# A change to a kernel

A Trainium2 kernel in raw Bass. Each change is traced through the code before it is run; then its result is given, and at the end why.

## The inputs

From the reference program:

~~~python
D_MODEL = 1024
BATCH = 1
SEQ = 256
DEPTH = 2
RMS_EPS = 1e-6
MASK_VALUE = -1e30
LB_FLOOR = 1e-20
ATT_DK = 64
ATT_HEADS = D_MODEL // (2 * ATT_DK)
ATT_DV = 2 * ATT_DK
ATT_QK_WIDTH = ATT_HEADS * 2 * ATT_DK
ATT_V_WIDTH = ATT_HEADS * ATT_DV
ATT_BLOCK = 128
POOL_WINDOWS = (2, 4, 8, 16)
POOL_GROUPS = 4
POOL_WIDTH = D_MODEL
POOL_GW = POOL_WIDTH // POOL_GROUPS
HGRN_DK = 128
HGRN_DV = 128
HGRN_HEADS = D_MODEL // HGRN_DV
HGRN_K_WIDTH = HGRN_HEADS * HGRN_DK
HGRN_V_WIDTH = HGRN_HEADS * HGRN_DV
HGRN_CHUNK = 64
N_BRANCHES = 3
IN_SIZES = (ATT_QK_WIDTH, ATT_QK_WIDTH, ATT_V_WIDTH, POOL_WIDTH,
            HGRN_K_WIDTH, HGRN_K_WIDTH, HGRN_V_WIDTH, HGRN_V_WIDTH, N_BRANCHES * D_MODEL)
IN_COLS = sum(IN_SIZES)
PEER_HEADS = 8
PEER_DQ = 256
PEER_DHALF = PEER_DQ // 2
PEER_NKEYS = 128
PEER_NEXPERTS = PEER_NKEYS * PEER_NKEYS
PEER_TOPK = 16
PEER_TOKEN_BLOCK = 128
kernel_name = "hybrid_diffattn_pool_hgrn2_peer_adaln"
_drawn_inputs = setup_inputs
def setup_inputs(seed: int = 0) -> dict:
    key = jax.random.key(seed)
    ks = jax.random.split(key, 19)
    D = D_MODEL
    def nrm(k, shape, scale):
        return jax.random.normal(k, shape, jnp.float32) * scale
    return {
        "x": nrm(ks[0], (BATCH, SEQ, D), 1.0),
        "c": nrm(ks[1], (BATCH, D), 1.0),
        "ada_w": nrm(ks[2], (DEPTH, D, 6 * D), 0.5 * D ** -0.5),
        "ada_b": nrm(ks[3], (DEPTH, 6 * D), 0.02),
        "norm_mix_g": 1.0 + nrm(ks[4], (DEPTH, D), 0.05),
        "w_in": nrm(ks[5], (DEPTH, D, IN_COLS), D ** -0.5),
        "diff_lambda": nrm(ks[6], (DEPTH, 4, ATT_DK), 0.1),
        "diff_subln_g": 1.0 + nrm(ks[7], (DEPTH, ATT_DV), 0.05),
        "pool_w": nrm(ks[8], (DEPTH, POOL_GROUPS, POOL_GW, POOL_GW), POOL_GW ** -0.5),
        "pool_scale": 1.0 + nrm(ks[9], (DEPTH, POOL_WIDTH), 0.05),
        "hgrn_lower_bounds": 1.0 + nrm(ks[10], (DEPTH, HGRN_K_WIDTH), 0.1),
        "hgrn_norm_g": 1.0 + nrm(ks[11], (DEPTH, HGRN_DV), 0.05),
        "w_out": nrm(ks[12], (DEPTH, D, D), D ** -0.5),
        "norm_ffn_g": 1.0 + nrm(ks[13], (DEPTH, D), 0.05),
        "peer_w_query": nrm(ks[14], (DEPTH, D, PEER_HEADS * PEER_DQ), D ** -0.5),
        "peer_sub_keys": nrm(ks[15], (DEPTH, 2, PEER_NKEYS, PEER_DHALF), PEER_DHALF ** -0.5),
        "peer_u": nrm(ks[16], (DEPTH, PEER_NEXPERTS, D), D ** -0.5),
        "peer_v": nrm(ks[17], (DEPTH, PEER_NEXPERTS, D), 1.0),
        "final_g": 1.0 + nrm(ks[18], (D,), 0.05),
    }
def setup_inputs(seed=0):
    import zlib
    import numpy as np
    out = dict(_drawn_inputs(seed))
    spreads = {}
    factors = {'hgrn_lower_bounds': 26.098}
    for name, (base, spread) in spreads.items():
        noise = np.random.default_rng([zlib.crc32(name.encode()), seed]).standard_normal(out[name].shape)
        drawn = base * np.exp(spread * noise) if base else spread * noise
        out[name] = __import__('jax').numpy.asarray(drawn.astype(out[name].dtype))
    for name, factor in factors.items():
        out[name] = (out[name] * factor).astype(out[name].dtype)
    return out
~~~

## The kernel

This version passes the check below. Parts that the changes do not touch are left out, as marked.

~~~python
import math
from contextlib import ExitStack
import concourse.bass as bass
from concourse import mybir
F32 = mybir.dt.float32
U32 = mybir.dt.uint32
U8 = mybir.dt.uint8
I32 = mybir.dt.int32
ALU = mybir.AluOpType
ACT = mybir.ActivationFunctionType
AX = mybir.AxisListType.X
P = 128
D = 1024
T = 256
NT = T // P
DEPTH = 2
KC = D // P
HEADS = 8
PAIRS = HEADS // 2
SECT = 11
# ... lines 21 to 24 left out
EPS = 1e-6
# ... lines 26 to 29 left out
GROUP = 4
GROUPS = TOPK // GROUP
HGROUPS = NT * GROUPS
LGROUPS = HEADS * HGROUPS
CH = 256
ADA_CHUNKS = 2 * D // CH
BLOCKS = (3, 2)
BLOCK0 = (0, 3 * HEADS)
BIG = 2.0 ** 32
LN_BIG = 32 * math.log(2.0)
B_Z = (0, 1, 2)
# ... lines 41 to 46 stand in the diff
def lambda_init(layer):
    return 0.8 - 0.6 * math.exp(-0.3 * layer)
def mixed(l):
    return (HEADS + 1) * l + 1
def dotted(l):
    return (LGROUPS + 1) * l + 1
def summed(l):
    return (LGROUPS + 4) * l + 4
class Chain:
    def __init__(self, eng, sem):
        self.eng, self.sem, self.base, self.n = eng, sem, 0, 0
# ... lines 58 to 60 left out
    def sync(self):
        self.eng.wait_ge(self.sem, self.base + self.n)
def build(nc, x, c, ada_w, ada_b, norm_mix_g, w_in, diff_lambda, diff_subln_g, pool_w, pool_scale,
          hgrn_lower_bounds, hgrn_norm_g, w_out, norm_ffn_g, peer_w_query, peer_sub_keys,
          peer_u, peer_v, final_g, out):
    with ExitStack() as ctx:
        def sb(name, shape, dt=F32):
            return ctx.enter_context(nc.sbuf_tensor(name, shape, dt))
        def sem(name):
            return ctx.enter_context(nc.semaphore(name))
        PS = ctx.enter_context(nc.psum_tensor("PS", [P, 8, 512], F32))
        def bank(b):
            return PS[:, b, :]
        xs = sb("xs", [P, NT, D])
        tok = sb("tok", [P, NT, D])
        hT = sb("hT", [P, KC, T])
        ada = sb("ada", [P, 6, D])
# ... lines 78 to 82 left out
        wo_sb = wbuf[0][:, 0:KC * D].rearrange("p (k n) -> p k n", k=KC)
# ... lines 84 to 86 left out
        ringv = [r[:].rearrange("p (k n) -> p k n", k=KC) for r in ring]
# ... lines 88 to 93 left out
        M = sb("M", [P, 2 * MSZ])
# ... lines 95 to 106 left out
        qT = M[:, 2048:2560].rearrange("p (a t) -> p a t", a=2)
        keys_raw = M[:, 2560:2816].rearrange("p (a d) -> p a d", a=2)
        keysT = M[:, 2816:3072].rearrange("p (a d) -> p a d", a=2)
# ... lines 110 to 125 left out
        ident = sb("ident", [P, P])
# ... lines 127 to 134 left out
        mhalf = sb("mhalf", [P, 4])
# ... lines 136 to 151 left out
        ms = sb("ms", [P, 4])
        rsb = sb("rsb", [P, 4])
        rs = sb("rs", [P, 4])
# ... lines 155 to 170 left out
        s_small, s_keys, s_wo, s_pw = sem("s_small"), sem("s_keys"), sem("s_wo"), sem("s_pw")
        s_w = [sem("s_w0"), sem("s_w1")]
        s_r = [sem(f"s_r{j}") for j in range(4)]
# ... lines 174 to 182 left out
        s_vc = sem("s_vc")
# ... lines 184 to 188 left out
        s_chunk = sem("s_chunk")
# ... lines 190 to 193 left out
        s_ms, s_rs = sem("s_ms"), sem("s_rs")
        s_tok = sem("s_tok")
        s_tp = sem("s_tp")
        s_hTa, s_hTd = sem("s_hTa"), sem("s_hTd")
        s_z, s_zev = sem("s_z"), sem("s_zev")
        s_F, s_ln = sem("s_F"), sem("s_ln")
        s_sc, s_mx, s_exp = sem("s_sc"), sem("s_mx"), sem("s_exp")
        s_D, s_E, s_X = sem("s_D"), sem("s_E"), sem("s_X")
        s_A, s_atp, s_at, s_avp = sem("s_A"), sem("s_atp"), sem("s_at"), sem("s_avp")
        s_lv, s_AH, s_op = sem("s_lv"), sem("s_AH"), sem("s_op")
# ... lines 204 to 209 stand in the diff
        s_dot, s_gel, s_diag, s_vacc = sem("s_dot"), sem("s_gel"), sem("s_diag"), sem("s_vacc")
        s_peer = sem("s_peer")
        s_fin = sem("s_fin")
        w_in_v = [w_in[l].rearrange("(k p) (s n) -> k p s n", p=P, s=SECT) for l in range(DEPTH)]
        ada_w_v = [ada_w[l].rearrange("(k p) n -> p k n", p=P) for l in range(DEPTH)]
# ... lines 215 to 220 stand in the diff
            return (jm * BLOCKS[l] + p) % 2
        def block_cols(m, p):
            return m * CH if p == 2 else m * (2 * CH) + (2 * D + p * CH)
# ... lines 224 to 227 left out
        def _(sp):
            sp.dma_start(rows24[0:8, :], c.rearrange("o (k n) -> (o k) n", k=8)).then_inc(s_par, 16)
            sp.dma_start(rows24[8:24, :], hgrn_lower_bounds.rearrange("l (k n) -> (l k) n", k=8)
                         ).then_inc(s_par, 16)
            def load_small(l):
                sp.dma_start(lamr[:], brow(diff_lambda[l].rearrange("a n -> (a n)"), 256)).then_inc(s_small, 16)
                sp.dma_start(subg[:], brow(diff_subln_g[l], P)).then_inc(s_small, 16)
                sp.dma_start(ng[:], brow(hgrn_norm_g[l], P)).then_inc(s_small, 16)
            adaf = ada[:].rearrange("p a n -> p (a n)")
            def load_bias_row(l, lo, hi):
                sp.dma_start(adaf[0:1, lo:hi], ada_b[l:l + 1, lo:hi]).then_inc(s_bias, 16)
            def load_gain(v):
                sp.dma_start(gain, brow(v, D)).then_inc(s_gain, 16)
            def load_first(i):
                sp.dma_start(firstv[i % 4], ada_w_v[0][:, :, i * CH:(i + 1) * CH]).then_inc(s_r[i % 4], 16)
            def load_wq(l, h, j):
                sp.dma_start(ringv[j], wq_v[l][:, :, bass.ds(h * CH, CH)]).then_inc(s_r[j], 16)
            for i in range(4):
                load_first(i)
            sp.dma_start(adaf[:, 0:2 * D], brow(ada_b[0, 0:2 * D], 2 * D)).then_inc(s_bias, 16)
            for i in range(4, ADA_CHUNKS):
                sp.wait_ge(s_chunk, i - 3)
                load_first(i)
                if i == 4:
                    load_gain(norm_mix_g[0])
                    sp.dma_start(xs[:], x[0].rearrange("(t p) d -> p t d", p=P)).then_inc(s_x, 16)
# ... lines 254 to 261 stand in the diff
                                 ).then_inc(s_pw, 16)
                    sp.dma_start(psc[:].rearrange("p a n -> p (a n)"),
                                 pool_scale[l:l + 1, bass.ds(g * T, T)].to_broadcast([P, T])).then_inc(s_pw, 16)
                def load_blocks(m, first=False):
                    for p in range(BLOCKS[l]):
                        b = m * BLOCKS[l] + (BLOCK0[l] + p)
                        layer = l + 1 if p == 2 else l
                        cols = m * CH if p == 2 else m * (2 * CH) + (2 * D + p * CH)
                        for s in range(2):
                            if not (first and l == 0 and p == 0):
# ... lines 272 to 284 stand in the diff
                    sp.wait_ge(s_tok, 1)
                    load_bias_row(1, 0, 2 * D)
                load_blocks(0, True)
                with sp.Fori(1, PAIRS) as g:
                    for j in range(2):
                        sp.wait_ge(s_z, UNITS * HEADS * l + (g * 2 + (j - 1)) * UNITS)
                        load_w(g * 2 + j, j)
                        load_blocks(g * 2 + (j - 1))
                    sp.wait_ge(s_mix, g * 2 + mixed(l))
                    load_pool(g)
                sp.wait_ge(s_z, UNITS * (HEADS * l + 7))
                sp.dma_start(wo_sb, w_out[l].rearrange("(k p) n -> p k n", p=P)).then_inc(s_wo, 16)
# ... lines 297 to 305 stand in the diff
                    load_small(l + 1)
                with sp.Fori(1, HEADS) as h:
                    sp.wait_ge(s_chunk, h + (ADA_CHUNKS + HEADS * l))
                    load_wq(l, h, 0)
            sp.wait_ge(s_fin, 1)
            sp.dma_start(out[0].rearrange("(t p) d -> p t d", p=P), tok[:]).then_inc(s_out, 16)
            sp.wait_ge(s_out, 16)
        @block.gpsimd
        def _(pool):
            pc = Chain(pool, s_pc)
# ... lines 316 to 330 left out
            for i in range(LEVELS):
# ... lines 332 to 337 left out
                pc.sync()
                last = nc.gpsimd.affine_select(out=v, in_=v, compare_op=ALU.is_ge, fill=0.0, base=m - 1,
                                               pattern=[[0, 2], [2 * m, nb], [0, m]], channel_multiplier=-1)
                if i < LEVELS - 1:
                    pc(last)
            last.then_inc(s_const, 1)
            pool.wait_ge(s_cstv, 1)
            for a in (0, 256):
                n = 256 if a == 0 else 128
# ... lines 347 to 363 stand in the diff
                    o = part[block_part(l, jm, p)]
                    for s in range(2):
                        w = braw[:, s]
                        pool.wait_ge(s_b[s], b * 16 + 16)
                        pc(tt(w, w, cact[:, 4 * s:4 * s + 4].unsqueeze(2).to_broadcast([P, 4, CH]), ALU.mult))
                        pc.sync()
                        pc(tt(w[:, 0:2], w[:, 0:2], w[:, 2:4], ALU.add))
                        pc.sync()
                        if s == 0:
                            if not (first and l == 0):
                                pool.wait_ge(s_pused, b - 1)
                            tt(o, w[:, 0], w[:, 1], ALU.add).then_inc(s_bused, 1)
                        else:
# ... lines 377 to 379 left out
                            tt(o, o, w[:, 0], ALU.add).then_inc(s_bused, 1)
# ... lines 381 to 393 left out
                start = pc.n
                with pool.Fori(0, PAIRS - 1) as g:
                    pc.base, pc.n = g * (2 + 10 * BLOCKS[l]) + start, 0
                    step(g * 2, 0, True)
                    step(g * 2 + 1, 1, True)
                assert pc.n == 2 + 10 * BLOCKS[l]
# ... lines 400 to 406 stand in the diff
                        pool.wait_ge(s_route, h * NT + (2 * HEADS * l + t + 1))
                    if l or gi or not isinstance(h, int) or h:
                        pool.wait_ge(s_dot, h * HGROUPS + (dotted(l) + gi - 1))
                    apart(pool)
                    for s in range(GROUP):
                        k = q * GROUP + s
# ... lines 413 to 415 left out
                def gather_v(h, gi):
                    t, q = gi // GROUPS, gi % GROUPS
                    pool.wait_ge(s_vacc, h * HGROUPS + (summed(l) + gi - 1))
# ... lines 419 to 424 left out
                def head(h, more):
                    for gi in range(HGROUPS):
                        if gi + 1 < HGROUPS:
                            gather_u(h, gi + 1)
                        elif more:
# ... lines 430 to 435 left out
            rsqrt(NR * DEPTH, NT, D)
        @block.scalar
        def _(act):
# ... lines 439 to 453 stand in the diff
                def evac(n, j, u, g=None):
                    b = bank(B_Z[u % 3])
                    unit_ready(n, u)
                    if u == 0:
                        nc.scalar.mul(qk[j][:, 0, :], b[:, 0:T], 0.125)
                        nc.scalar.activation(qk[j][:, 1, :], b[:, T:2 * T], ACT.Copy).then_inc(s_zev, 1)
                    elif u == 1:
                        nc.scalar.activation(hq[j], b[:, 0:T], ACT.Copy)
                        nc.scalar.activation(e3[j][:, 0:2, :].rearrange("p a t -> p (a t)"), b, ACT.Exp, scale=-1.0)
                        nc.scalar.activation(e3[j][:, 2, :], b[:, T:2 * T], ACT.Exp).then_inc(s_zev, 1)
                    elif u == 2:
                        nc.scalar.activation(pb[:, j, 16:16 + T], b[:, 0:T], ACT.Copy).then_inc(s_zev, 1)
                    elif u in (3, 4):
                        nc.scalar.activation(vg[j][:, u - 3].rearrange("p a n -> p (a n)"), b[:, 0:256], ACT.Copy)
                        nc.scalar.activation(e4[j][:, u - 3, 0:3].rearrange("p a n -> p (a n)"), b[:, 128:512],
                                             ACT.Exp, scale=-1.0).then_inc(s_zev, 1)
                    else:
                        bv = b.rearrange("p (t a n) -> p t a n", t=2, a=2)
                        nc.scalar.activation(av[j], bv[:, :, 0, :], ACT.Copy)
                        nc.scalar.activation(e4[j][:, :, 3, :], bv[:, :, 1, :], ACT.Exp, scale=-1.0).then_inc(s_zev, 1)
                def step(n, m, jm, g):
                    jn = 1 - jm
                    act.wait_ge(s_F, m + (H0 + 1))
                    nc.scalar.activation(XD[:, 3, :], XD[:, 0, :], ACT.Ln).then_inc(s_ln, 1)
                    if n is not None:
                        if not (isinstance(n, int) and n < 2 and l == 0):
                            act.wait_ge(s_mix, n + (mixed(l) - 1))
                        evac(n, jn, 0)
                    act.wait_ge(s_mx, m + (H0 + 1))
# ... lines 483 to 489 left out
                    act.wait_ge(s_D, m + (H0 + 1))
                    xf = XD.rearrange("p l t -> p (l t)")
                    nc.scalar.activation(xf, xf, ACT.Exp).then_inc(s_E, 1)
                    if n is not None:
# ... lines 494 to 497 left out
                        for u in range(3, UNITS):
                            evac(n, jn, u)
                if l:
                    act.wait_ge(s_mix, mixed(l) - 1)
                for u in range(UNITS):
                    evac(0, 0, u)
                with act.Fori(0, PAIRS - 1) as g:
                    step(g * 2 + 1, g * 2, 0, g)
# ... lines 506 to 516 stand in the diff
                def route_exp(h, t):
                    act.wait_ge(s_rmx, h * NT + (2 * HEADS * l + t + 1))
                    nc.scalar.activation(ge[:], ts[:], ACT.Exp, bias=rmx[:, 0:1],
                                         accum_out=rmx[:, 1:2]).then_inc(s_rexp, 1)
                def head(h, more):
                    for gi in range(HGROUPS):
                        act.wait_ge(s_dot, h * HGROUPS + (dotted(l) + gi + 1))
                        nc.scalar.activation(gel[gi % 2][:], dots[gi % 2][:], ACT.Gelu).then_inc(s_gel, 1)
                        if gi == 2:
                            route_exp(h, 1)
                            if more:
# ... lines 528 to 534 stand in the diff
                head(HEADS - 1, False)
        @block.tensor
        def _(pe):
            mm = nc.tensor.matmul
            pe.wait_ge(s_const, 1)
            pe.wait_ge(s_par, 32)
            nc.tensor.transpose(bank(B_Q)[:, 0:24], rows24[:], ident[0:24, 0:24]).then_inc(s_colps, 1)
            pe.wait_ge(s_cb, 1)
            for n in range(ADA_CHUNKS):
                pe.wait_ge(s_r[n % 4], 16 * (n // 4 + 1))
                if n >= 2:
                    pe.wait_ge(s_adaadd, n - 1)
                for k in range(KC):
# ... lines 548 to 569 stand in the diff
                        pe.wait_ge(s_w[j], (n - j) * (64) + (64 * H0 + 128))
                    if not (isinstance(n, int) and n == 0 and u < 3):
                        pe.wait_ge(s_zev, (n + H0) * UNITS + (u - 2))
                    elif l:
                        pe.wait_ge(s_zev, H0 * UNITS)
                    if u < 3:
                        for i, s in enumerate(((AQ, AK), (HQ, HF), (PP,))[u]):
                            for k in range(KC):
                                ins = mm(b[:, i * T:(i + 1) * T], wz[j][:, k, s, :], hT[:, k, :],
                                         start=(k == 0), stop=(k == KC - 1))
                    elif u in (3, 4):
                        t = u - 3
                        for k in range(KC):
                            ins = mm(b, hT[:, k, t * P:(t + 1) * P], wz[j][:, k, HI:ZP + 1, :],
                                     start=(k == 0), stop=(k == KC - 1))
                    else:
                        for t in range(NT):
                            for k in range(KC):
# ... lines 588 to 593 stand in the diff
                    def block_total(p, dst):
                        pe.wait_ge(s_part, m * BLOCKS[l] + (BLOCK0[l] + p + 1))
                        mm(dst, ones[:], part[block_part(l, jm, p)], start=True, stop=True).then_inc(s_pused, 1)
# ... lines 597 to 602 stand in the diff
                    for a, b in enumerate((B_S0, B_S1)):
                        r = slice(64 * a, 64 * a + 64)
                        mm(bank(b)[:, 0:256], qk[jm][r, 0, P:T], qk[jm][r, 1, :], start=True, stop=True)
                        i = mm(bank(b)[:, 256:384], qk[jm][r, 0, 0:P], qk[jm][r, 1, 0:P], start=True, stop=True)
# ... lines 607 to 623 left out
                    i.then_inc(s_lv, 1)
# ... lines 625 to 644 left out
                    if jm == 1:
                        pe.wait_ge(s_pooled, g + (PAIRS * l + 1))
                        pe.wait_ge(s_pw, g * 32 + (32 * PAIRS * l + 32))
                        for t in range(NT):
                            for hf in range(2):
                                i = mm(bank(B_LA)[:, t * T:(t + 1) * T], pooled[:, hf, t * P:(t + 1) * P],
                                       pwt[:, hf, :], start=(hf == 0), stop=(hf == 1))
                        i.then_inc(s_y, 1)
                    proj(5)
                for u in range(UNITS):
                    project(0, 0, u)
                with pe.Fori(0, PAIRS - 1) as g:
                    step(g * 2 + 1, g * 2, 0, g)
# ... lines 658 to 681 stand in the diff
                        for k in range(KC):
                            i = mm(bank(B_Q)[:, a * T:(a + 1) * T], ringv[0][:, k, a * P:(a + 1) * P], hT[:, k, :],
                                   start=(k == 0), stop=(k == KC - 1))
# ... lines 685 to 692 stand in the diff
                            i = mm(bank(B_SC)[:, o:o + P], qT[:, a, t * P:(t + 1) * P], keysT[:, a, :],
                                   start=True, stop=True)
                    i.then_inc(s_psc, 1)
                def expert_sum(h, gi, last=False):
                    t = gi // GROUPS
                    pe.wait_ge(s_diag, h * HGROUPS + (LGROUPS * l + gi + 1))
                    pe.wait_ge(s_v[gi % 2], h * (16 * HGROUPS * GROUP // 2)
                               + 64 * (LGROUPS // 2 * l + gi // 2 + 1))
                    for s in range(GROUP):
                        for hf in range(2):
                            i = mm(bank(B_ACC + 2 * t + hf), diag[:, gi % 2, s, :],
                                   vbuf[:, gi % 2, s, hf * 512:(hf + 1) * 512], start=False,
                                   stop=(last and s == GROUP - 1), skip_group_check=True)
                    i.then_inc(s_vacc, 1)
                def head(h, more):
                    for gi in range(HGROUPS):
                        if more and gi == 3:
                            key_scores(h + 1)
# ... lines 711 to 723 stand in the diff
        @block.vector
        def _(dve):
            v = nc.vector
# ... lines 727 to 733 left out
            def dot(o, a, b, acc):
                return v.tensor_tensor_reduce(out=o, in0=a, in1=b, scale=1.0, scalar=0.0, op0=ALU.mult,
                                              op1=ALU.add, accum_out=acc)
# ... lines 737 to 772 left out
            copy(cb, cact[:].unsqueeze(2).to_broadcast([P, KC, P])).then_inc(s_cb, 1)
# ... lines 774 to 780 left out
            ch(sts(oml[:], lbp[:], -1.0, 1.0, ALU.mult, ALU.add))
            ch.sync()
            ch(v.tensor_tensor(dlt[:], lbm[:], lbp[:], ALU.subtract))
            def add_ada(r, b, col0):
                dve.wait_ge(s_chunk, r + 1)
                a = ada[:].rearrange("p a n -> p (a n)")[:, bass.ds(col0, CH)]
                v.tensor_tensor(a, bank(b)[:, 0:CH], a, ALU.add).then_inc(s_adaadd, 1)
# ... lines 788 to 811 stand in the diff
            for l in range(DEPTH):
                H0 = HEADS * l
                dve.wait_ge(s_small, 48 * (l + 1))
                ch(dot(lamr[:, 0:64], lamr[:, 0:64], lamr[:, 64:128], small[:, 24:25]))
                dot(lamr[:, 128:192], lamr[:, 128:192], lamr[:, 192:256], small[:, 25:26]).then_inc(s_lamd, 1)
# ... lines 817 to 824 stand in the diff
                    ch(copy(ada[:].rearrange("p a n -> p (a n)")[:, bass.ds(block_cols(h, p), CH)], src))
                def forget(h, j):
                    dve.wait_ge(s_zev, h * UNITS + (H0 * UNITS + 2))
                    e = e3[j].rearrange("p a t -> p (a t)")
                    ch(sts(e, e, 1.0, None, ALU.add, ALU.bypass))
# ... lines 830 to 832 left out
                    ch(sts(XD[:, 2, :], e3[j][:, 1, :], oml[:, l, bass.ds(h, 1)], lbm[:, l, bass.ds(h, 1)], ALU.mult, ALU.add))
# ... lines 834 to 838 left out
                    stt(XD[:, 0, :], XD[:, 1, :], 1.0, XD[:, 2, :], ALU.add, ALU.mult).then_inc(s_F, 1)
                def step(h, j, g, more=True):
                    one = H0 + 1
                    mg = tok[:, :, bass.ds(h * P, P)]
                    if j == 1:
                        dve.wait_ge(s_zev, h * UNITS + (H0 * UNITS + 3))
# ... lines 845 to 899 left out
                    copy(AT.rearrange("p b q -> p (b q)"), bank(B_S0)[:, 0:384]).then_inc(s_at, 1)
                    dve.wait_ge(s_lv, h + one)
# ... lines 902 to 919 left out
                    dve.wait_ge(s_zev, h * UNITS + (H0 * UNITS + 6))
# ... lines 921 to 936 left out
                    ch(copy(osb[:, 0:2, :].rearrange("p a n -> p (a n)"), bank(B_S1)[:, 0:T]))
                    block_out(h, 0, bank(B_S1)[:, 256:512])
                    if more:
# ... lines 940 to 945 stand in the diff
                        if i < 3:
# ... lines 947 to 955 stand in the diff
                    for t in range(2):
                        ch(stt(osb[:, 2 + t, :], osb[:, 2 + t, :], rs[:, 2 + t:3 + t], gr[:, t, :], ALU.mult, ALU.mult))
                    ch.sync()
                    i = v.tensor_tensor(mg, mg, osb[:, 2:4, :], ALU.add)
                    if j == 1:
# ... lines 961 to 963 left out
                        ch(v.tensor_tensor(sp2, bank(B_LA).rearrange("p (t n) -> p t n", t=2), sp2, ALU.mult))
                        ch.sync()
                        mp = tok[:, :, bass.ds(g * T, T)]
                        i = v.tensor_tensor(mp, mp, sp2, ALU.add)
                    i.then_inc(s_mix, 1)
# ... lines 969 to 973 left out
                    step(g * 2 + 1, 1, g)
                assert ch.n == MIX_CHAIN[l], ch.n
# ... lines 976 to 995 stand in the diff
                    ch.sync()
                    apart(dve)
                    ch(v.max_index(ids, vals, src))
                def top16(vals, ids, src, scratch, freed=None):
# ... lines 1000 to 1003 left out
                        ch.sync()
                    else:
# ... lines 1006 to 1013 stand in the diff
                          h + (HEADS * l + 1) if t == 1 and a == 1 else None)
                def route_pairs(h, t):
# ... lines 1016 to 1018 left out
                    ch(v.tensor_tensor(cv, sv[:, 0, :].unsqueeze(2).to_broadcast([P, TOPK, TOPK]),
                                       sv[:, 1, :].unsqueeze(1).to_broadcast([P, TOPK, TOPK]), ALU.add))
# ... lines 1021 to 1023 left out
                    sts(rmx[:, 0:1], ts[:, 0:1], -1.0, None, ALU.mult, ALU.bypass).then_inc(s_rmx, 1)
# ... lines 1025 to 1038 left out
                def route_end(h, t, first=False):
                    if not first:
                        dve.wait_ge(s_vacc, h * HGROUPS + (summed(l) + (t - 1) * GROUPS))
                    sts(idx[t][:], idfl[:], float(NEXP * l), None, ALU.add, ALU.bypass).then_inc(s_route, 1)
                    dve.wait_ge(s_rexp, h * NT + (2 * HEADS * l + t + 1))
# ... lines 1044 to 1046 left out
                def dot_group(h, gi):
                    t = gi // GROUPS
                    dve.wait_ge(s_u[gi % 2], h * (16 * HGROUPS * GROUP // 2) + 64 * (LGROUPS // 2 * l + gi // 2 + 1))
# ... lines 1050 to 1054 left out
                    i.then_inc(s_dot, 1)
                def diag_group(h, gi):
                    t, q = gi // GROUPS, gi % GROUPS
                    dve.wait_ge(s_gel, h * HGROUPS + (LGROUPS * l + gi + 1))
                    dve.wait_ge(s_vacc, h * HGROUPS + (summed(l) + gi - 1))
# ... lines 1060 to 1066 left out
                def head(h, more):
                    for gi in range(HGROUPS):
# ... lines 1069 to 1071 left out
                        if t == 0 or more:
                            if q == 0:
                                route_half(nh, nt, 0)
                            elif q == 1:
                                route_half(nh, nt, 1)
                            elif q == 2:
                                route_pairs(nh, nt)
# ... lines 1079 to 1086 stand in the diff
                with dve.Fori(0, HEADS - 1) as h:
                    ch.base, ch.n = h * PEER_CHAIN + start, 0
                    head(h, True)
# ... lines 1090 to 1092 left out
                dve.wait_ge(s_vacc, summed(l) + LGROUPS)
                for t in range(NT):
                    for hf in range(2):
                        c0 = hf * 512
# ... lines 1097 to 1099 left out
                v.tensor_tensor(xs[:, 1, :], xs[:, 1, :], tok[:, 1, :], ALU.add).then_inc(s_peer, 1)
# ... lines 1101 to 1103 left out
            dot(tok[:, 1, :], xs[:, 1, :], xs[:, 1, :], ms[:, 1:2]).then_inc(s_ms, 1)
            dve.wait_ge(s_rs, NR * DEPTH + 1)
            ch(stt(tok[:, 0, :], xs[:, 0, :], rs[:, 0:1], gain, ALU.mult, ALU.mult))
            stt(tok[:, 1, :], xs[:, 1, :], rs[:, 1:2], gain, ALU.mult, ALU.mult).then_inc(s_fin, 1)
# ... lines 1108 to 1123 left out
~~~

## The check

Each version is built for the chip and then run in the instruction-level simulator with its race detector on. The run must end, and the outputs must be finite and agree with the reference within bounds. A version can fail by a data race, a semaphore race, a deadlock, NaN or inf, wrong values, a read of memory that it has not written, or a refusal by the build. The simulator fills memory that was never written with NaN and refuses most reads of bytes that still belong to an earlier tile.

## Change 1, to the kernel above

~~~diff
--- before.py
+++ after.py
@@ -41,6 +41,9 @@
 B_S0, B_S1, B_LA, B_LB, B_O = 3, 4, 5, 6, 7
 B_Q, B_SC, B_ADA = 0, 1, (2, 3)
 B_ACC = 4
+B_WO = ((0, 1), (2, B_LB))
+B_KEYS = B_S1
+B_H = ((B_S0, B_LA), (B_S1, B_O))
 UNITS = 6
 MIX_CHAIN = tuple(150 + 2 * n for n in BLOCKS)
 PEER_CHAIN = 99
@@ -204,6 +207,8 @@
         s_pooled, s_y = sem("s_pooled"), sem("s_y")
         s_mix = sem("s_mix")
         s_wod = sem("s_wod")
+        s_q0, s_q0ev = sem("s_q0"), sem("s_q0ev")
+        s_psc0 = sem("s_psc0")
         s_kt, s_kte = sem("s_kt"), sem("s_kte")
         s_qev, s_psc, s_scfree = sem("s_qev"), sem("s_psc"), sem("s_scfree")
         s_rmx, s_rexp, s_route = sem("s_rmx"), sem("s_rexp"), sem("s_route")
@@ -215,6 +220,7 @@
         wq_v = [peer_w_query[l].rearrange("(k p) n -> p k n", p=P) for l in range(DEPTH)]
         u_rows = peer_u.rearrange("l e d -> (l e) d")
         v_rows = peer_v.rearrange("l e d -> (l e) d")
+        WTAIL = range(-(-2 * GROUP * D // (SECT * P)), KC)
         def brow(v, n):
             return v.rearrange("(o n) -> o n", o=1).to_broadcast([P, n])
         def block_part(l, jm, p):
@@ -254,8 +260,8 @@
             load_small(0)
             load_bias_row(0, 2 * D, 6 * D)
             for l in range(DEPTH):
-                def load_w(h, j):
-                    for k in range(KC):
+                def load_w(h, j, chunks=range(KC)):
+                    for k in chunks:
                         sp.dma_start(wz[j][:, k], w_in_v[l][k][:, :, bass.ds(h * P, P)]).then_inc(s_w[j], 16)
                 def load_pool(g):
                     sp.dma_start(pwt[:], pool_w[l, bass.ds(g, 1), :, :].rearrange("o (h p) d -> p (o h) d", p=P)
@@ -272,13 +278,19 @@
                                 sp.wait_ge(s_bused, b * 2 + (s - 1))
                             sp.dma_start(braw[:, s], ada_w_v[layer][:, 4 * s:4 * s + 4, bass.ds(cols, CH)]
                                          ).then_inc(s_b[s], 16)
-                if l:
+                if l == 0:
+                    load_w(0, 0)
+                    sp.wait_ge(s_chunk, ADA_CHUNKS)
+                    load_w(1, 1)
+                else:
+                    load_w(0, 0, WTAIL)
+                    load_w(1, 1, WTAIL)
+                    sp.wait_ge(s_dot, dotted(l - 1) + LGROUPS)
+                    load_w(0, 0, range(WTAIL[0]))
+                    sp.wait_ge(s_vacc, summed(l - 1) + LGROUPS)
+                    load_w(1, 1, range(WTAIL[0]))
                     sp.wait_ge(s_peer, l)
                     load_bias_row(l, 2 * D, 6 * D)
-                load_w(0, 0)
-                if l == 0:
-                    sp.wait_ge(s_chunk, ADA_CHUNKS)
-                load_w(1, 1)
                 load_pool(0)
                 sp.wait_ge(s_gused, 2 * l + 1)
                 if l == 0:
@@ -297,9 +309,10 @@
                 load_blocks(HEADS - 1)
                 sp.wait_ge(s_bused, 2 * (BLOCK0[l] + HEADS * BLOCKS[l]))
                 load_gain(norm_ffn_g[l])
-                sp.wait_ge(s_mix, mixed(l) + HEADS)
+                sp.wait_ge(s_mix, mixed(l) + HEADS - 1)
+                sp.dma_start(keys_raw, peer_sub_keys[l].rearrange("a k d -> k a d")).then_inc(s_keys, 16)
+                sp.wait_ge(s_lv, HEADS * (l + 1))
                 load_wq(l, 0, 0)
-                sp.dma_start(keys_raw, peer_sub_keys[l].rearrange("a k d -> k a d")).then_inc(s_keys, 16)
                 sp.wait_ge(s_gused, 2 * l + 2)
                 load_gain(norm_mix_g[l + 1] if l + 1 < DEPTH else final_g)
                 if l + 1 < DEPTH:
@@ -347,17 +360,17 @@
                 off = 0 if a == 0 else 128
                 nc.gpsimd.affine_select(out=nd[:, a:a + n], in_=nd[:, a:a + n], compare_op=ALU.is_ge, fill=MASKED,
                                         base=P - off, pattern=[[-1, n]], channel_multiplier=1).then_inc(s_const, 1)
-            def rsqrt(k, n, width):
+            def rsqrt(k, n, width, c=0):
                 pool.wait_ge(s_ms, k + 1)
                 apart(pool)
-                pc(nc.gpsimd.tensor_scalar(rsb[:, 0:n], ms[:, 0:n], 1.0 / width, EPS, ALU.mult, ALU.add))
+                pc(nc.gpsimd.tensor_scalar(rsb[:, c:c + n], ms[:, c:c + n], 1.0 / width, EPS, ALU.mult, ALU.add))
                 pc.sync()
-                nc.gpsimd.tensor_tensor(rs[:, 0:n], rsb[:, 0:n], mhalf[:, 0:n], ALU.pow).then_inc(s_rs, 1)
-            NR = HEADS + 2
+                nc.gpsimd.tensor_tensor(rs[:, c:c + n], rsb[:, c:c + n], mhalf[:, 0:n], ALU.pow).then_inc(s_rs, 1)
+            NR = HEADS + 3
             for l in range(DEPTH):
                 rsqrt(NR * l, NT, D)
                 pool.wait_ge(s_bias, 16 * (3 + l))
-                pool.wait_ge(s_tok, 2 * l + 1)
+                pool.wait_ge(s_tok, 3 * l + 1)
                 tt = nc.gpsimd.tensor_tensor
                 def block_sums(m, jm, p, first=False):
                     b = m * BLOCKS[l] + (BLOCK0[l] + p)
@@ -400,7 +413,8 @@
                 pc.base, pc.n = 0, start + (PAIRS - 1) * pc.n
                 step(HEADS - 2, 0, True)
                 step(HEADS - 1, 1, False)
-                rsqrt(NR * l + HEADS + 1, NT, D)
+                for t in range(NT):
+                    rsqrt(NR * l + HEADS + 1 + t, 1, D, t)
                 def gather_u(h, gi):
                     t, q = gi // GROUPS, gi % GROUPS
                     if q == 0:
@@ -439,15 +453,15 @@
             act.wait_ge(s_pcol, 1)
             nc.scalar.activation(small[:, 0:8], col[:, 0:8], ACT.Exp, scale=-1.0)
             nc.scalar.activation(lbp[:].rearrange("p a n -> p (a n)"), small[:, 8:24], ACT.Exp).then_inc(s_pexp, 1)
-            def evac_hT(n):
-                for b in range(2):
-                    act.wait_ge(s_tp, 4 * n + b + 1)
-                    nc.scalar.activation(hT[:, 2 * b:2 * b + 2, :].rearrange("p k t -> p (k t)"), bank(b),
-                                         ACT.Copy).then_inc(s_hTa, 1)
+            def evac_hT(l, n, b):
+                act.wait_ge(s_tp, 12 * l + 4 * n + b + 1)
+                nc.scalar.activation(hT[:, 2 * b:2 * b + 2, :].rearrange("p k t -> p (k t)"), bank(b),
+                                     ACT.Copy).then_inc(s_hTa, 1)
             for l in range(DEPTH):
                 act.wait_ge(s_lamd, l + 1)
                 nc.scalar.activation(small[:, 26:28], small[:, 24:26], ACT.Exp).then_inc(s_lame, 1)
-                evac_hT(3 * l)
+                for b in range(2):
+                    evac_hT(l, 0, b)
                 H0 = HEADS * l
                 def unit_ready(n, u):
                     act.wait_ge(s_z, (n + H0) * UNITS + (u + 1))
@@ -506,11 +520,25 @@
                     step(g * 2 + 2, g * 2 + 1, 1, g)
                 step(HEADS - 1, HEADS - 2, 0, PAIRS - 1)
                 step(None, HEADS - 1, 1, PAIRS - 1)
-                evac_hT(3 * l + 1)
+                for b in range(3):
+                    evac_hT(l, 1, b)
                 act.wait_ge(s_kt, l + 1)
-                nc.scalar.activation(keysT.rearrange("p a d -> p (a d)"), bank(B_SC)[:, 0:256],
+                nc.scalar.activation(keysT.rearrange("p a d -> p (a d)"), bank(B_KEYS)[:, 0:256],
                                      ACT.Copy).then_inc(s_kte, 1)
-                evac_hT(3 * l + 2)
+                evac_hT(l, 1, 3)
+                for t in range(NT):
+                    for i in range(2):
+                        act.wait_ge(s_tp, 12 * l + 8 + 2 * t + i + 1)
+                        nc.scalar.activation(hT[:, 4 * i:4 * i + 4, t * P:(t + 1) * P],
+                                             bank(B_H[t][i]).rearrange("p (k n) -> p k n", k=4), ACT.Copy
+                                             ).then_inc(s_hTa, 1)
+                    if t == 0:
+                        act.wait_ge(s_q0, l + 1)
+                    else:
+                        act.wait_ge(s_chunk, ADA_CHUNKS + HEADS * l + 1)
+                    nc.scalar.activation(qT[:, :, t * P:(t + 1) * P],
+                                         bank(2 * t)[:, 0:2 * P].rearrange("p (a n) -> p a n", a=2), ACT.Copy
+                                         ).then_inc(s_q0ev if t == 0 else s_qev, 1)
                 def q_evac(h):
                     act.wait_ge(s_chunk, h + (ADA_CHUNKS + HEADS * l + 1))
                     nc.scalar.activation(qT.rearrange("p a t -> p (a t)"), bank(B_Q), ACT.Copy).then_inc(s_qev, 1)
@@ -528,7 +556,6 @@
                                 q_evac(h + 1)
                         if gi == GROUPS + 2 and more:
                             route_exp(h + 1, 0)
-                q_evac(0)
                 route_exp(0, 0)
                 with act.Fori(0, HEADS - 1) as h:
                     head(h, True)
@@ -548,22 +575,20 @@
                     i = mm(bank(B_ADA[n % 2])[:, 0:CH], cb[:, k, :], firstv[n % 4][:, k, :],
                            start=(k == 0), stop=(k == KC - 1))
                 i.then_inc(s_chunk, 1)
-            def transpose_tok():
-                for b in range(4):
-                    for k in (2 * b, 2 * b + 1):
-                        for t in range(NT):
-                            o = (k % 2) * T + t * P
-                            i = nc.tensor.transpose(bank(b)[:, o:o + P], tok[:, t, k * P:(k + 1) * P], ident[:])
-                    i.then_inc(s_tp, 1)
-            def hT_ready(n):
-                pe.wait_ge(s_hTa, 2 * (n + 1))
-                pe.wait_ge(s_hTd, 2 * (n + 1))
-            NR = HEADS + 2
+            def transpose_tok(b):
+                for k in (2 * b, 2 * b + 1):
+                    for t in range(NT):
+                        o = (k % 2) * T + t * P
+                        i = nc.tensor.transpose(bank(b)[:, o:o + P], tok[:, t, k * P:(k + 1) * P], ident[:])
+                i.then_inc(s_tp, 1)
+            NR = HEADS + 3
             for l in range(DEPTH):
                 H0 = HEADS * l
-                pe.wait_ge(s_tok, 2 * l + 1)
-                transpose_tok()
-                hT_ready(3 * l)
+                pe.wait_ge(s_tok, 3 * l + 1)
+                for b in range(4):
+                    transpose_tok(b)
+                pe.wait_ge(s_hTa, 10 * l + 2)
+                pe.wait_ge(s_hTd, 2 * l + 2)
                 def project(n, j, u):
                     b = bank(B_Z[u % 3])
                     if u == 0:
@@ -588,6 +613,11 @@
                                 ins = mm(b[:, t * 256:(t + 1) * 256], hT[:, k, t * P:(t + 1) * P],
                                          wz[j][:, k, AV:ZR + 1:ZR - AV, :], start=(k == 0), stop=(k == KC - 1))
                     ins.then_inc(s_z, 1)
+                def out_proj(t, hf, chunks):
+                    for k in chunks:
+                        i = mm(bank(B_WO[t][hf]), hT[:, k, t * P:(t + 1) * P], wo_sb[:, k, hf * 512:(hf + 1) * 512],
+                               start=(k == 0), stop=(k == KC - 1))
+                    return i
                 def step(n, m, jm, g):
                     jn = 1 - jm
                     one = H0 + 1
@@ -597,6 +627,16 @@
                     def proj(u):
                         if n is not None:
                             project(n, jn, u)
+                        elif u == 0:
+                            pe.wait_ge(s_zev, UNITS * (H0 + HEADS))
+                            pe.wait_ge(s_mix, mixed(l) + HEADS - 2)
+                            for b in range(3):
+                                transpose_tok(b)
+                        elif u in (2, 3, 4):
+                            if u == 2:
+                                pe.wait_ge(s_hTa, 10 * l + 5)
+                                pe.wait_ge(s_wo, 16 * (l + 1))
+                            out_proj((u - 2) // 2, (u - 2) % 2, range(KC - 2))
                     proj(0)
                     pe.wait_ge(s_ms, m + (NR * l + 1))
                     pe.wait_ge(s_zev, (m + H0) * UNITS + 1)
@@ -658,24 +698,42 @@
                     step(g * 2 + 2, g * 2 + 1, 1, g)
                 step(HEADS - 1, HEADS - 2, 0, PAIRS - 1)
                 step(None, HEADS - 1, 1, PAIRS - 1)
+                pe.wait_ge(s_ms, NR * l + HEADS + 1)
+                pe.wait_ge(s_keys, 16 * (l + 1))
+                for a in range(2):
+                    i = nc.tensor.transpose(bank(B_KEYS)[:, a * P:(a + 1) * P], keys_raw[:, a, :], ident[:])
+                i.then_inc(s_kt, 1)
+                out_proj(1, 1, range(KC - 2))
                 pe.wait_ge(s_mix, mixed(l) + HEADS)
-                transpose_tok()
-                hT_ready(3 * l + 1)
-                pe.wait_ge(s_wo, 16 * (l + 1))
+                transpose_tok(3)
+                pe.wait_ge(s_hTa, 10 * l + 6)
                 for t in range(NT):
                     for hf in range(2):
+                        i = out_proj(t, hf, (KC - 2, KC - 1))
+                    i.then_inc(s_wod, 1)
+                for t in range(NT):
+                    pe.wait_ge(s_tok, 3 * l + 2 + t)
+                    if t == 1:
+                        pe.wait_ge(s_kte, l + 1)
+                    for k in range(KC):
+                        i = nc.tensor.transpose(bank(B_H[t][k // 4])[:, k % 4 * P:(k % 4 + 1) * P],
+                                                tok[:, t, k * P:(k + 1) * P], ident[:])
+                        if k % 4 == 3:
+                            i.then_inc(s_tp, 1)
+                    pe.wait_ge(s_hTa, 10 * l + 8 + 2 * t)
+                    if t == 0:
+                        pe.wait_ge(s_r[0], 16 * (ADA_CHUNKS // 4 + HEADS * l + 1))
+                    for a in range(2):
                         for k in range(KC):
-                            i = mm(bank(B_ACC + 2 * t + hf), hT[:, k, t * P:(t + 1) * P],
-                                   wo_sb[:, k, hf * 512:(hf + 1) * 512], start=(k == 0), stop=(k == KC - 1))
-                    i.then_inc(s_wod, 1)
-                pe.wait_ge(s_keys, 16 * (l + 1))
-                for a in range(2):
-                    i = nc.tensor.transpose(bank(B_SC)[:, a * P:(a + 1) * P], keys_raw[:, a, :], ident[:])
-                i.then_inc(s_kt, 1)
-                pe.wait_ge(s_kte, l + 1)
-                pe.wait_ge(s_tok, 2 * l + 2)
-                transpose_tok()
-                hT_ready(3 * l + 2)
+                            i = mm(bank(2 * t)[:, a * P:(a + 1) * P], ringv[0][:, k, a * P:(a + 1) * P],
+                                   hT[:, k, t * P:(t + 1) * P], start=(k == 0), stop=(k == KC - 1))
+                    i.then_inc(s_q0 if t == 0 else s_chunk, 1)
+                    if t == 0:
+                        pe.wait_ge(s_q0ev, l + 1)
+                        pe.wait_ge(s_kte, l + 1)
+                        for a in range(2):
+                            i = mm(bank(B_SC)[:, a * P:(a + 1) * P], qT[:, a, 0:P], keysT[:, a, :], start=True, stop=True)
+                        i.then_inc(s_psc0, 1)
                 def queries(h):
                     pe.wait_ge(s_r[0], h * 16 + 16 * (ADA_CHUNKS // 4 + HEADS * l + 1))
                     for a in range(2):
@@ -685,8 +743,7 @@
                     i.then_inc(s_chunk, 1)
                 def key_scores(h):
                     pe.wait_ge(s_qev, h + (HEADS * l + 1))
-                    if not (isinstance(h, int) and h == 0 and l == 0):
-                        pe.wait_ge(s_scfree, h + HEADS * l)
+                    pe.wait_ge(s_scfree, h + HEADS * l)
                     for t in range(NT):
                         for a in range(2):
                             o = (t * 2 + a) * P
@@ -711,13 +768,16 @@
                         expert_sum(h, gi, not more and gi % GROUPS == GROUPS - 1)
                         if more and gi == 2:
                             queries(h + 1)
-                queries(0)
-                key_scores(0)
                 pe.wait_ge(s_cb, l + 2)
                 for b in range(4):
                     i = mm(bank(B_ACC + b), diag[:, 1, GROUP - 1, :], hT[:, 0:2, :], start=True, stop=False,
                            skip_group_check=True)
                     i.then_inc(s_vacc, 1)
+                pe.wait_ge(s_qev, HEADS * l + 1)
+                pe.wait_ge(s_rmx, 2 * HEADS * l + 1)
+                for a in range(2):
+                    i = mm(bank(B_SC)[:, (2 + a) * P:(3 + a) * P], qT[:, a, P:T], keysT[:, a, :], start=True, stop=True)
+                i.then_inc(s_psc, 1)
                 with pe.Fori(0, HEADS - 1) as h:
                     head(h, True)
                 head(HEADS - 1, False)
@@ -788,24 +848,31 @@
             dve.wait_ge(s_bias, 16)
             for i in range(ADA_CHUNKS):
                 add_ada(i, B_ADA[i % 2], i * CH)
-            def normed(n, k, sh, sc):
+            def fold_gain(n, sc):
                 dve.wait_ge(s_gain, 16 * (n + 1))
                 ch.sync()
                 stt(ada[:, sc, :], ada[:, sc, :], 1.0, gain, ALU.add, ALU.mult).then_inc(s_gused, 1)
-                ch(dot(tok[:, 0, :], xs[:, 0, :], xs[:, 0, :], ms[:, 0:1]))
-                dot(tok[:, 1, :], xs[:, 1, :], xs[:, 1, :], ms[:, 1:2]).then_inc(s_ms, 1)
+            def normed(n, k, sh, sc, tiles):
+                for t in tiles:
+                    i = dot(tok[:, t, :], xs[:, t, :], xs[:, t, :], ms[:, t:t + 1])
+                    if t != tiles[-1]:
+                        ch(i)
+                i.then_inc(s_ms, 1)
                 dve.wait_ge(s_rs, k + 1)
                 dve.wait_ge(s_gused, n + 1)
-                for t in range(NT):
+                for t in tiles:
                     ch(stt(tok[:, t, :], xs[:, t, :], rs[:, t:t + 1], ada[:, sc, :], ALU.mult, ALU.mult))
                 ch.sync()
-                ch(v.tensor_tensor(tok[:, 0, :], tok[:, 0, :], ada[:, sh, :], ALU.add))
-                return v.tensor_tensor(tok[:, 1, :], tok[:, 1, :], ada[:, sh, :], ALU.add)
-            def evac_hT(n):
+                for t in tiles:
+                    i = v.tensor_tensor(tok[:, t, :], tok[:, t, :], ada[:, sh, :], ALU.add)
+                    if t != tiles[-1]:
+                        ch(i)
+                i.then_inc(s_tok, 1)
+            def evac_hT(l):
                 for b in (2, 3):
-                    dve.wait_ge(s_tp, 4 * n + b + 1)
+                    dve.wait_ge(s_tp, 12 * l + b + 1)
                     copy(hT[:, 2 * b:2 * b + 2, :].rearrange("p k t -> p (k t)"), bank(b)).then_inc(s_hTd, 1)
-            NR = HEADS + 2
+            NR = HEADS + 3
             dve.wait_ge(s_x, 16)
             dve.wait_ge(s_const, 3)
             dve.wait_ge(s_adaadd, ADA_CHUNKS)
@@ -817,8 +884,9 @@
                 dve.wait_ge(s_lame, l + 1)
                 ch(stt(lamn[:], small[:, 27:28], -lambda_init(l), small[:, 26:27], ALU.add, ALU.subtract))
                 sts(subg[:], subg[:], 1.0 - lambda_init(l), None, ALU.mult, ALU.bypass).then_inc(s_mix, 1)
-                normed(2 * l, NR * l, 0, 1).then_inc(s_tok, 1)
-                evac_hT(3 * l)
+                fold_gain(2 * l, 1)
+                normed(2 * l, NR * l, 0, 1, (0, 1))
+                evac_hT(l)
                 def lview(a, lv, ck2=True):
                     return a.rearrange("p (b w m) -> p b w m", w=2, m=1 << lv)
                 def block_out(h, p, src):
@@ -940,6 +1008,9 @@
                         forget(h + 1, 1 - j)
                     dve.wait_ge(s_op, h + one)
                     ch(copy(osb[:, 2:4, :].rearrange("p a n -> p (a n)"), bank(B_O)[:, 0:T]))
+                    block_out(h, 1, bank(B_O)[:, 256:512])
+                    if BLOCKS[l] == 3:
+                        block_out(h, 2, bank(B_LB)[:, 0:256])
                     ch.sync()
                     for i in range(4):
                         ins = dot(am[:, 0:P], osb[:, i, :], osb[:, i, :], ms[:, i:i + 1])
@@ -947,9 +1018,6 @@
                             ch(ins)
                             ch.sync()
                     ins.then_inc(s_ms, 1)
-                    block_out(h, 1, bank(B_O)[:, 256:512])
-                    if BLOCKS[l] == 3:
-                        block_out(h, 2, bank(B_LB)[:, 0:256])
                     dve.wait_ge(s_rs, h + (NR * l + 2))
                     for t in range(2):
                         ch(stt(mg[:, t, :], osb[:, t, :], rs[:, t:t + 1], ga[:, t, :], ALU.mult, ALU.mult))
@@ -976,20 +1044,19 @@
                 ch.base, ch.n = 0, start + (PAIRS - 1) * MIX_CHAIN[l]
                 step(HEADS - 2, 0, PAIRS - 1)
                 step(HEADS - 1, 1, PAIRS - 1, False)
-                evac_hT(3 * l + 1)
+                fold_gain(2 * l + 1, 4)
                 for t in range(NT):
                     dve.wait_ge(s_wod, NT * l + t + 1)
                     for hf in range(2):
                         c0 = hf * 512
-                        ch(v.tensor_tensor(tok[:, t, c0:c0 + 512], bank(B_ACC + 2 * t + hf), ada[:, 2, c0:c0 + 512], ALU.mult))
-                ch.sync()
-                for t in range(NT):
+                        ch(v.tensor_tensor(tok[:, t, c0:c0 + 512], bank(B_WO[t][hf]), ada[:, 2, c0:c0 + 512], ALU.mult))
+                    ch.sync()
                     ch(v.tensor_tensor(xs[:, t, :], xs[:, t, :], tok[:, t, :], ALU.add))
-                normed(2 * l + 1, NR * l + HEADS + 1, 3, 4).then_inc(s_tok, 1)
-                dve.wait_ge(s_tok, 2 * l + 2)
+                    ch.sync()
+                    normed(2 * l + 1, NR * l + HEADS + 1 + t, 3, 4, (t,))
+                dve.wait_ge(s_tok, 3 * l + 3)
                 v.memset(dots[1][:], 0.0).then_inc(s_dot, 1)
                 v.memset(diag[:, 1, GROUP - 1, :], 0.0).then_inc(s_cb, 1)
-                evac_hT(3 * l + 2)
                 def top8(vals, ids, src):
                     apart(dve)
                     ch(v.max(out=vals, in_=src))
@@ -1006,8 +1073,10 @@
                         i.then_inc(s_scfree, 1)
                         dve.wait_ge(s_scfree, freed)
                     top8(vals[:, 8:16], ids[:, 8:16], scratch)
-                def route_half(h, t, a):
-                    if a == 0:
+                def route_half(h, t, a, first=False):
+                    if first:
+                        dve.wait_ge(s_psc0, l + 1)
+                    elif a == 0:
                         dve.wait_ge(s_psc, h + (HEADS * l + 1))
                     o = (t * 2 + a) * P
                     top16(sv[:, a, :], iu[:, a, :], bank(B_SC)[:, o:o + P], wk,
@@ -1079,8 +1148,8 @@
                                 route_end(nh, nt, False)
                         ch.sync()
                         diag_group(h, gi)
-                route_half(0, 0, 0)
-                route_half(0, 0, 1)
+                route_half(0, 0, 0, True)
+                route_half(0, 0, 1, True)
                 route_pairs(0, 0)
                 route_end(0, 0, True)
                 start = ch.n
~~~

### Trace

1. Diff hunks in order.
- Constants: `B_WO` (banks 0, 1, 2, 6), `B_KEYS` (4), `B_H` (3, 5 and 4, 7).
- New semaphores `s_q0`, `s_q0ev`, `s_psc0`.
- `WTAIL` = range(ceil(8192/1408), 8) = 6, 7.
- SP: `load_w` takes chunks. In layer 1 tails load first, then heads after `s_dot` and `s_vacc`. Keys load after `mixed(l) + HEADS - 1`, wq after `s_lv`.
- Pool: `rsqrt` has a column, `NR` = 11, the ffn norm is two calls, `s_tok` becomes 3 per layer.
- ACT: `evac_hT(l, n, b)`, keys copy from bank 4, per-tile hT and qT copies, `q_evac(0)` gone.
- PE: per-bank `transpose_tok`, `out_proj` split into k 0..5 and 6..7, per-tile transposes and queries, head 0's scores split.
- DVE: `fold_gain` split from `normed`, `block_out` moved before the ms dots, ffn norm per tile, `route_half` with `first`.

2. Weight loads. `s_w[j]` gains 2·16 + 6·16 = 128 per head's load, the same as eight chunks, and PE waits for (n-j)·64 + 64·H0 + 128. The tail begins at 6·1408 = 8448 floats, past the 8192 of one two-slot gather buffer and past `wo_sb`. The heads wait for `s_dot` at dotted(0)+64 = 65 and `s_vacc` at 68, the last dot and last expert sum of layer 0. Which `wbuf` holds the u rows and which the v rows is in lines left out; the waits fit u in 0 and v in 1.

3. Keys load early. `s_mix` counts 9l+1 at `subg`, then one per head, so mixed+7 means head 6 is done. `keys_raw` is `M[:, 2560:2816]`. The visible per-parity shapes (qk 512, hq 256, e3 768, vg 512, e4 1024, av 256) add to 3328, so these columns appear to lie in the j=0 half, which head 7 does not use. The layout lines are left out.

4. wq early into `ring[0]`. `s_lv` rises once per head, so HEADS·(l+1) is head 7's level matmuls. What `ring[0]` aliases in the mixer is left out and stays unproved. Does `load_small(l+1)` now overwrite `subg` too soon? It follows `s_gused` at 2l+2, which `fold_gain(2 * l + 1, 4)` raises after step 7 and a `ch.sync()`; that closes it.

5. Early transposes in the last step. PE waits `s_zev` at 6·(H0+8), so banks 0..2 are evacuated, and `s_mix` at mixed+6, heads 0..5 done. Banks 0..2 take k = 0..5, columns 0..767. The pool term of pair 2 ended at head 5, and pair 3 writes 768..1023. No overlap with DVE's later writes.

6. hT overwrite. ACT copies bank b after `s_tp` ≥ 12l+4+b+1. The Trainium skill's TensorE page says matmuls start and complete in program order, so head 7's projections have finished reading hT. Counts of `s_tp` per layer: 4 + 3 + 1 + 4 = 12. Counts of `s_hTa`: 2 + 3 + 1 + 4 = 10, with waits at 2, 5, 6, 8, 10. All agree.

7. Could `pe.wait_ge(s_hTa, 10 * l + 5)` deadlock? ACT reaches those copies after `s_F`, `s_mx`, `s_D` of head 7. The score matmuls come right after `proj(0)`; the position of `proj(2)` and the place of `s_D` are partly left out. ACT's step needs XD and the maxima, which come ahead of the level matmuls; the printed lines show no cycle. `s_wo` is loaded before SP's later waits.

8. Open accumulation groups. Banks 0, 1, 2 get k 0..5 with start at k=0; bank 6 gets its part after the step. The PSUM page warns that a second first matmul in a bank clears the first group's bits. Between the two parts PE writes banks 3..7 for head 7, bank 4 for keys and bank 3 for `transpose_tok(3)`; in the printed lines nothing else enters 0, 1, 2, and bank 6 is opened only after the step. The final chunks (6, 7) stop at 7.

9. Bank 6 and bank 4 reuse. PE waits `s_ms` at NR·l+9, head 7's dots. DVE's read `bank(B_LB)[:, 0:256]` now stands before a `ch.sync()` ahead of those dots, and `block_out(h, 0, ...)` on bank 4 is earlier still. The bank DVE still reads after ms is `B_LA` = 5, which PE does not write until `s_tok`. Moving `block_out` crosses no wait on PE: between `s_op` and its old place there was only the engine's own chain. The chain total of 150+2n is unchanged.

10. Per-tile norm. DVE waits `s_wod` NT·l+t+1, reads banks 0, 1 while PE completes 2, 6: different banks. `tok[:, t]` is overwritten after the transposes that precede `s_wod`. `s_ms` per layer is 1+8+2 = 11 = NR; the pool calls use k = 11l+9+t and wait k+1, and the DVE waits `s_rs` at the same k+1. The pool's columns are c = t in ms, rsb and rs, and `mhalf[:, 0:1]` matches in width. The dot's output into tok and the following `stt` are ordered through `s_ms` and `s_rs`.

11. Tile transposes. t=0 uses banks 3 and 5: bank 3 was evacuated (`s_hTa` 10l+6), bank 5 was read before `s_mix`. t=1 uses 4 and 7: `pe.wait_ge(s_kte, l + 1)` closes bank 4, and bank 7 was read before ms. ACT waits 12l+8+2t+i+1, matching two increments per tile.

12. Queries. Tile 0 goes to bank 0, read out by DVE before `s_tok` 3l+2; tile 1 to bank 2, read before 3l+3. `ring[0]` waits for 16·(2+8l+1) by `ADA_CHUNKS` = 8, the first-load count plus one. `s_chunk` rises only after tile 1, so SP's next `load_wq` cannot overwrite early. qT halves: ACT writes 0:P, raises `s_q0ev`; PE waits for it and for `s_kte`.

13. Scores in bank 1. Does PE write columns 256:512 while DVE reads 0:256? PE waits `s_rmx` at 16l+1, raised in `route_pairs(0, 0)` after both top16 reads. That closes the collision. `s_psc` still gives one per head; `key_scores(h)` for h ≥ 1 waits `s_scfree` h+8l.
- ACT raises `s_qev` before `route_exp(0, 0)`, so no cycle with `s_rmx`.

14. Seeds into banks 4..7. They follow `s_hTa` 10l+10 for 4, 5, 7, and `s_cb` after the DVE's read of bank 6. hT is finite there and diag's slot is zero. Closed.

15. Layer 1's start: `s_tok` 3l+1 = 4, transposes into banks 0..3, `s_hTd` 2l+2 = 4; pool's `s_tok` agrees. `load_bias_row(1, 0, 2 * D)` still waits the first tok.

16. Weighing. Every counter agrees and each moved PSUM access has a wait. The riskiest new access is the out_proj write to bank 6 against DVE's block read, closed by `pe.wait_ge(s_ms, NR * l + HEADS + 1)` with the moved `block_out`. What remains open is aliasing of `ring[0]` and `wbuf`, in lines left out. The forecast is a pass.

Verdict before the run: it passes the check (chance of passing: 82 in 100).

### Result

The version passed the check.

## Why change 1 passed

A near version failed with a data race:

~~~text
PsumBankConflict: PSUM bank conflict (core 0): PE WRITE(PS) and the earlier DVE READ(PS) both use PSUM bank 6, partitions 0-31, and nothing orders them: the earlier instruction is DVE instruction #793 and engine PE is only synchronized with DVE instructions through #791.
Prior Instruction I-5873 : DVE TensorCopy out=[dt.float32@ada_set+1792:[[6144, 128], [1, 256]]] in=[dt.float32@PS_set+3072:[[4096, 128], [1, 256]]]  update:S[s_vc]++1
[cut]
~~~

From that version to this one:

~~~diff
--- before.py
+++ after.py
@@ -1009,4 +1009,7 @@
                     dve.wait_ge(s_op, h + one)
                     ch(copy(osb[:, 2:4, :].rearrange("p a n -> p (a n)"), bank(B_O)[:, 0:T]))
+                    block_out(h, 1, bank(B_O)[:, 256:512])
+                    if BLOCKS[l] == 3:
+                        block_out(h, 2, bank(B_LB)[:, 0:256])
                     ch.sync()
                     for i in range(4):
@@ -1016,7 +1019,4 @@
                             ch.sync()
                     ins.then_inc(s_ms, 1)
-                    block_out(h, 1, bank(B_O)[:, 256:512])
-                    if BLOCKS[l] == 3:
-                        block_out(h, 2, bank(B_LB)[:, 0:256])
                     dve.wait_ge(s_rs, h + (NR * l + 2))
                     for t in range(2):
~~~

The easiest place to break is bank 6. `B_WO` puts the second token tile's upper half in `B_LB`, and PE opens that group with `out_proj(1, 1, range(KC - 2))` with `pe.wait_ge(s_ms, NR * l + HEADS + 1)` as its last wait on DVE. The earlier kernel made every output-projection write wait for `s_mix` at `mixed(l) + HEADS`, which comes after all of head 7's DVE reads.

What keeps it right is the position of `block_out(h, 2, bank(B_LB)[:, 0:256])`. It now stands before `ch.sync()` and the four dots, the last of which does `ins.then_inc(s_ms, 1)`. The chain wait completes the copy before that increment. In layer 0 the count is 1 for the first norm plus 8 heads, 9, exactly the value PE waits for.

The near version had the copies after the increment. Its message names a DVE read at PS offset 3072, which is 6·512, bank 6, and an output at 1792, which is 7·256: head 7, block 2. PE was synchronized only through #791, likely the last dot; the read is #793. The printed part of the message does not say which PE instruction writes; it is likely this `out_proj`. The bank rule is the message's, and the PSUM page states it too. Layer 1 has two blocks, so only layer 0 has this read.

The trace in hindsight. The forecast was right. Step 9 decided it: it found the moved `block_out` ahead of `ch.sync()` and the `s_ms` wait, and step 16 named the same pair as the riskiest access. The recounts hold: 12 `s_tp`, 10 `s_hTa` and 11 `s_ms` per layer, 8448 past 8192, and 3328 per parity.

Steps 2, 3, 4 and 7 rested partly on left-out lines: which `wbuf` holds the u rows, the layout of `M`, what `ring[0]` aliases, and the place of `proj(2)` and `s_D`. The pass settles these doubts for the simulator's run; it shows nothing of a chip run, which is not run.

To carry over. When a PSUM write is moved from a late semaphore to an earlier one, list every read of that bank by the other engine and check that each completes before the increment now waited for, including reads that merely stand a few lines after it.
